# A change to a kernel

A Trainium2 kernel in raw Bass. Each change is traced through the code before it is run; then its result is given, and at the end why.

## The inputs

From the reference program:

~~~python
D_MODEL = 1024
BATCH = 1
SEQ = 256
DEPTH = 2
HEAD_DIM = 64
ROPE_THETA = 10000.0
EPS = 1e-6
Q_BLOCK = 128
A_HEADS = 4
MOBA_BLOCK = 256
MOBA_TOPK = 3
B_HEADS = 8
B_KV_HEADS = 2
WINDOW = 128
C_HEADS = 4
C_HALF = HEAD_DIM // 2
N_BRANCH = 3
D_FF = 2816
CONV_W = 3
A_W = A_HEADS * HEAD_DIM
B_QW = B_HEADS * HEAD_DIM
B_KVW = B_KV_HEADS * HEAD_DIM
C_W = C_HEADS * HEAD_DIM
IN_SIZES = (A_W, A_W, A_W, B_QW, B_KVW, B_KVW, C_W, C_W, C_W, N_BRANCH * D_MODEL)
IN_COLS = sum(IN_SIZES)
SPLIT_POINTS = tuple(np.cumsum(IN_SIZES)[:-1].tolist())
DEPTH_2 = 4
N_MIXERS = 3
RET_HEADS = 4
RET_DK = D_MODEL // RET_HEADS
RET_DV = 2 * RET_DK
RET_CHUNK = 128
GN_EPS = 1e-5
LRU_WIDTH = (5 * D_MODEL) // 4
LRU_BLOCKS = 10
LRU_BLOCK_DIM = LRU_WIDTH // LRU_BLOCKS
CONV_WIDTH = 4
LRU_C = 8.0
MLA_HEADS = 8
MLA_NOPE = 128
MLA_ROPE = 64
MLA_V = 128
MLA_Q_RANK = 384
MLA_KV_RANK = 256
ATTN_BLOCK = 128
D_FF_2 = 4 * D_MODEL
ROPE_BASE = 10000.0
LN_EPS = 1e-5
RMS_EPS = 1e-6
def setup_inputs(seed=0):
    out = dict(first_inputs(seed))
    for name, value in second_inputs(seed + 1).items():
        if name != "x":
            out[name + "_2"] = value
    return out
def setup_inputs(seed=0):
    import zlib
    import numpy as np
    out = dict(_drawn_inputs(seed))
    spreads = {}
    factors = {'qn_a': 8.0,
     'kn_a': 8.0,
     'qn_b': 8.0,
     'kn_b': 8.0,
     'sinks': 7.847,
     'qn_c': 4.759,
     'kn_c': 4.295,
     'subln': 4.365,
     'mlp_norm': 3.463,
     'conv_b': 5.791,
     'ret_gn_g_2': 8.0,
     'lru_conv_b_2': 8.0,
     'lru_b_a_2': 8.0,
     'lru_b_x_2': 8.0,
     'mla_q_norm_2': 8.0,
     'mla_kv_norm_2': 8.0,
     'mla_w_uq_2': 3.663}
    for name, (base, spread) in spreads.items():
        noise = np.random.default_rng([zlib.crc32(name.encode()), seed]).standard_normal(out[name].shape)
        drawn = base * np.exp(spread * noise) if base else spread * noise
        out[name] = __import__('jax').numpy.asarray(drawn.astype(out[name].dtype))
    for name, factor in factors.items():
        out[name] = (out[name] * factor).astype(out[name].dtype)
    return out
~~~

## The kernel

This version passes the check below. Parts that the changes do not touch are left out, as marked.

~~~python
from contextlib import ExitStack
import numpy as np
import concourse.bass as bass
from concourse import mybir
ALU = mybir.AluOpType
ACT = mybir.ActivationFunctionType
F32 = mybir.dt.float32
F32R = mybir.dt.float32r
I32 = mybir.dt.int32
AX = mybir.AxisListType.X
P = 128
S = 256
TT = S // P
D = 1024
DT = D // P
DEPTH = 2
ROWS_DMAS = 5 * DEPTH
HD = 64
EPS = 1e-6
LN_EPS = 1e-5
ALPHA = (2.0 * 4) ** 0.25
A_H, B_H, B_KV, C_H = 4, 8, 2, 4
# ... lines 23 to 39 left out
NBANK, NSUM = 8, 4
# ... lines 41 to 45 left out
C_SS64 = C_CC64 + TT * HD
C_CC32 = C_SS64 + TT * HD
# ... lines 48 to 60 left out
def shape_constants():
# ... lines 62 to 69 left out
    for dim, cc, ss in ((HD, C_CC64, C_SS64), (32, C_CC32, C_SS32)):
# ... lines 71 to 99 left out
class Ring:
# ... lines 101 to 104 left out
    def use(self, width, key=None, at=0):
        if key is not None:
            self.left[key] = [u for r, u in self.latest.items() if r >= width]
        self.width, self.at = width, at
# ... lines 109 to 119 left out
def plan():
    slots, banks, tabs, his = Ring(NSLOT), Ring(NBANK), Ring(1), Ring(1)
    banks.use(NSUM)
# ... lines 123 to 134 left out
    def head(name, weights, ns, out, keys, dmas=1):
        rows(name, 0)
        slot(weights, ns, dmas=dmas)
# ... lines 138 to 140 left out
    for L in range(DEPTH):
        head(f"n1{L}", f"w_in{L}", PAIRS[0], f"qkv{L}", [(6, tt) for tt in range(TT)])
        banks.use(NBANK)
# ... lines 144 to 151 left out
        bank(f"qk{L}", range(7))
        if L == 0:
            bank("par", [0])
        gate([3])
        bank(f"s{L}", range(4))
        gate([4, 5])
        bank(f"s{L}", range(4, 8))
        bank(f"pt{L}", range(4))
        bank(f"y{L}", [0])
        gate([6, 7])
        bank(f"s{L}", range(8, 12))
        bank(f"pt{L}", range(4, 8))
        bank(f"y{L}", [1])
        gate([8, 9])
        bank(f"s{L}", range(12, 16))
        bank(f"pt{L}", range(8, 12))
        bank(f"y{L}", [2])
        bank(f"s{L}", range(16, 20))
        gate([10])
        bank(f"pt{L}", [12, 13])
        bank(f"yt{L}", range(3), True)
        bank(f"y{L}", [3])
        gate([11])
        bank(f"pt{L}", [14, 15])
        bank(f"y{L}", [4])
        banks.use(NSUM, f"att{L}")
        slot(f"w_p{L}", [0])
        bank(f"m{L}", range(4))
        slot(f"w_p{L}", [1, 2])
        bank(f"m{L}", [4, 5])
        bank(f"yt{L}", [3], True)
        slot(f"w_p{L}", [3])
        bank(f"m{L}", [6, 8, 7, 9, 10, 11])
        for f in range(4):
            his.take(f"merged{L}", f)
        slot(f"w_out{L}", range(4))
        head(f"n2{L}", f"up{L}", [(0, i) for i in range(2)], f"uph{L}", range(TT), 2)
        bank(f"up{L}", [(0, 0)])
        his.take(f"hidb{L}", 0)
        for n in range(1, 11):
            slot(f"up{L}", [(n, 0), (n, 1)])
            bank(f"up{L}", [(n, 0)])
            if n == 1:
                bank(f"up{L}", [(0, 1)])
            bank(f"up{L}", [(n, 1)])
            if n < 9:
                slot(f"down{L}", [n])
            his.take(f"hidb{L}", n)
        slot(f"down{L}", range(9, 12))
    def mlp(n):
        head(f"ln{2 * n}", f"w1_{n}", range(2), f"w1h_{n}", range(TT))
        bank(f"w1_{n}", [0])
        his.take(f"hid{n}", 0)
        for s in range(2, 16):
            slot(f"w1_{n}", [s])
            bank(f"w1_{n}", [(s, j) for j in range(2)])
            if s == 2:
                bank(f"w1_{n}", [1])
            if s < 15:
                slot(f"w2_{n}", [s - 1])
        for s in range(1, 16):
            his.take(f"hid{n}", s)
        slot(f"w2_{n}", range(14, 17))
# ... lines 215 to 221 stand in the diff
            slot(k + "w", [c])
            bank(k + "w", [c])
        for c in (10, 12, 14):
            slot(k + "w", [c, c + 1])
            bank(k + "w", [(c, tt) for tt in range(TT)])
        tabs.take(k + "decay", 0, weight=16)
        bank(k + "s", range(4))
# ... lines 229 to 236 stand in the diff
        bank(k + "t", range(2, 8), True)
        slot(k + "wo", range(8))
    def layer_norm(n):
        tabs.take("ln", n, weight=32)
    retention(0)
    layer_norm(0)
    mlp(0)
    layer_norm(1)
    head("ln1", "lw", range(2), "lwh", range(TT))
    banks.use(NBANK)
    slot("lw", [2])
    bank("lw", [2, 0, 1])
    for c in (3, 4):
        slot("lw", [c])
        bank("lw", [c])
    tabs.take("lg", 0, weight=32)
    slot("lw", [5])
    bank("lw", [5])
    bank("lg", range(6))
    slot("lw", [6])
    bank("lw", [6])
    bank("lg", range(6, 10))
    banks.use(NSUM, "lru", 1)
    for c in range(7, 10):
        slot("lw", [c])
        bank("lw", [c])
    for g in range(3):
        his.take("lru", g)
    slot("lwo", range(5))
    layer_norm(2)
    mlp(1)
    layer_norm(3)
    rows("ln3", 0)
    slot("mw", [0, 1])
    bank("mw", [0])
    rows("ln3", 1)
    bank("mw", [1])
    banks.use(NBANK)
    slot("mw", [2], dmas=2)
    bank("mw", [2])
    bank("mc", [0, 1])
    bank("mk", [0])
    for f in range(5):
        his.take("mc", f)
    for i in range(4):
        slot("muq", [i], 3 * 2 * (NOPE + ROPE), dmas=4)
        bank("mq", ([0, 4], [1], [2, 5], [3])[i])
        if i == 0:
            bank("mc", [2])
    slot("mukv", range(2))
    bank("mkv", range(4))
    bank("ms", range(8))
    bank("mkv", [4, 6])
    bank("mp", range(4))
    bank("mkv", [5, 7])
    bank("my", range(2))
    bank("mp", range(4, 8))
    banks.use(NSUM, "mla")
    bank("mt", range(2), True)
    bank("my", range(2, 4))
    bank("mt", range(2, 4), True)
    slot("mwo", range(4))
    layer_norm(4)
# ... lines 300 to 306 left out
def build(nc, I, out):
    slots, banks, tabs, his = plan()
    with ExitStack() as ctx:
# ... lines 310 to 329 left out
        arena = sb("arena", 17408)
        zeros = sb("zeros", 512, dt=mybir.dt.bfloat16)
        bank = [ctx.enter_context(nc.psum_tensor(f"bank{r}", [P, 512], F32)) for r in range(NSUM)]
# ... lines 333 to 349 left out
        mt1 = area(0, 4, 512)
# ... lines 351 to 358 left out
        y1 = xn
# ... lines 360 to 363 left out
        cgv = area(0, 4, 2, S)
        sgl = area(2048, 4, S)
        hq = area(4096, 3, 2, S)
# ... lines 367 to 395 left out
        yT1 = parts(1, 0, 1, 2048, DT, S)
# ... lines 397 to 410 left out
        bank_full = [sem(f"bank_full{r}") for r in range(NBANK)]
        bank_read = [sem(f"bank_read{r}") for r in range(NBANK)]
        names = ("ident_loaded loaded gain_loaded pos_loaded x_loaded0 x_loaded1 rows_loaded grows_loaded tok_loaded zeroed angles_ready softplus_in softplus_exp lam_in lam_exp "
                 "x_squared var_ready std_ready xn_ready qk_squared qk_var qk_std c_scaled roped_ab roped_c "
                 "scores_max probs diff_ready yc_var yc_std yc_ready branches_added merge_added merged acc_full x_ready x_halves "
                 "conv_scaled silu_done hid_ready hid_used relu_done rot_out gn_var gn_std ro_gated "
                 "ry_ready lru_nl lru_gelu lru_exp lru_ratio lru_root lru_product lru_y mcT_ready ckv_squared ckv_var ckv_std cn_ready "
                 "mla_max mla_probs tab_full tab_free hi_out product_ready ln_mean ln_std ln_scaled trig_ready out_ready stored").split()
        V = {n: sem(n) for n in names}
# ... lines 420 to 422 left out
        class Splitter:
# ... lines 424 to 431 left out
            def through(self, u):
                self.upto(u.seq)
# ... lines 434 to 436 left out
        def _(sp):
# ... lines 438 to 463 left out
            for L in range(DEPTH):
# ... lines 465 to 496 left out
                put(slots[f"w_p{L}", 0], rows(of("w_pa"), 0))
                put(slots[f"w_p{L}", 1], rows(of("w_pb"), 0))
                put(slots[f"w_p{L}", 2], rows(of("w_pb"), 256))
                put(slots[f"w_p{L}", 3], rows(of("w_pc"), 0))
                for c in range(4):
                    put(slots[f"w_out{L}", c], rows(of("w_out"), c * 256))
# ... lines 503 to 607 left out
        def _(pe):
# ... lines 609 to 773 left out
            def down(name, s, hid0):
                pe.wait_ge(V["hid_ready"], hid0 + s)
                accumulate(slots[name, s], hidden(s), False, V["hid_used"])
# ... lines 777 to 787 left out
            pe.sem_inc(V["hid_used"], 1)
# ... lines 789 to 815 left out
            for L in range(DEPTH):
# ... lines 817 to 844 left out
                def probs(g, js, first, between=None):
# ... lines 846 to 857 left out
                    for j in range(nh):
                        in_sbuf(f"pt{L}", [js[j]])
                        for tt in range(TT):
                            if g == 0:
                                c = V1A + j * HD
                            elif g < 3:
                                c = V1B + (j % 2) * HD
                            else:
                                c = V1C + ((g - 3) * 2 + j) * HD
                            weighted(o[:, (tt * nh + j) * HD:(tt * nh + j + 1) * HD], pt1[:, g % 2, j, :],
                                     lambda k, c=c: v1[:, k, c:c + HD], tt,
# ... lines 869 to 895 left out
                def y_turned():
                    in_sbuf(f"y{L}", range(3))
                    for i in range(3):
                        transposes(banks[f"yt{L}", i], y1, 2 * i)
# ... lines 900 to 902 left out
                def merged(b, f):
                    ks = ((0, 1), (2, 3, 4, 5), (6, 7))[b]
                    o, end = open_bank(banks[f"m{L}", 4 * b + f])
                    for j in range(2):
                        for k in ks:
                            w, c = tall(slots[f"w_p{L}", k // 2].r), (2 * f + j) * P
                            product(o[:, j * S:(j + 1) * S], lambda i: w[i][:, k % 2, c:c + P],
                                    lambda i: yT1[i][:, k, :], k == ks[0], k == ks[-1],
                                    end if (j, k) == (1, ks[-1]) else None)
                in_sbuf(f"yt{L}", [0])
                arrived(slots[f"w_p{L}", 0])
                for f in range(4):
                    merged(0, f)
                freed(slots[f"w_p{L}", 0])
                in_sbuf(f"yt{L}", [1, 2])
                for c in (1, 2):
                    arrived(slots[f"w_p{L}", c])
# ... lines 920 to 922 left out
                transposes(banks[f"yt{L}", 3], y1, 6)
                merged(1, 2)
                in_sbuf(f"yt{L}", [3])
                arrived(slots[f"w_p{L}", 3])
                merged(2, 0)
                merged(1, 3)
                for c in (1, 2):
                    freed(slots[f"w_p{L}", c])
                for f in range(1, 4):
                    merged(2, f)
                freed(slots[f"w_p{L}", 3])
                sum_banks_left(f"att{L}")
                turned = rms_turned(f"n2{L}", 2 * L + 1)
                project(f"w_out{L}", 4, mrgs, lambda c: pe.wait_ge(V["merged"], L * 4 + (c + 1)), turned)
# ... lines 937 to 1144 left out
        def col(a, n=1):
            return stat[:, a:a + n]
# ... lines 1147 to 1153 left out
        Y_SSQ, Y_VAR, Y_STD, Y_R = 280, 288, 296, 304
# ... lines 1155 to 1161 left out
        def sm(g, k, tt=None, j=None):
# ... lines 1163 to 1198 left out
        def _(act):
# ... lines 1200 to 1208 left out
            for r in range(NBANK):
# ... lines 1210 to 1255 left out
            for L in range(DEPTH):
# ... lines 1257 to 1286 left out
                                last = A(o[:, tt, at:at + n], bank[u.r][:, c0:c0 + n], ACT.Copy)
                            last.then_inc(bank_read[u.r], 1)
                def gate(n):
                    u = banks[f"g{L}", n]
                    full(act, u)
                    copy(gat[:, 2 * n:2 * n + 2, :], bank[u.r][:, :].rearrange("p (a s) -> p a s", s=S), u,
                         func=ACT.Tanh, scale=0.5)
                def turned(js, g):
                    for i, j in enumerate(js):
                        u = banks[f"pt{L}", j]
                        full(act, u)
                        copy(pt1[:, g % 2, i, :], bank[u.r][:, 0:MAP], u)
                def gate_split(n):
                    weights.through(slots[f"w_in{L}", 9 + n])
                gate_split(3)
                gate(0)
                gate_split(4)
                gate(1)
                gate_split(5)
                gate(2)
                for i in range(0, 7, 2):
                    u = banks[f"qk{L}", i]
                    n = 2 if i < 6 else 1
                    full(act, u)
                    copy(qkT[:, 2 * i:2 * i + n, :], bank[u.r][:, 0:n * S].rearrange("p (a s) -> p a s", s=S), u)
                gate_split(6)
                gate(3)
                def softmax(g):
                    exps("scores_max", "probs", g, L * 5 + (g + 1), (HD if g < 3 else 32) ** -0.5, sc1,
                         g in (1, 2))
                gate_split(7)
                softmax(0)
                act.wait_ge(V["lam_in"], L + 1)
                A(col(LAM_E, 2), col(LAM, 2), ACT.Exp).then_inc(V["lam_exp"], 1)
                gate(4)
                gate_split(8)
                gate(5)
                turned((0, 1, 2, 3), 0)
                gate_split(9)
                softmax(1)
                gate(6)
                gate_split(10)
                gate(7)
                turned((4, 5, 6, 7), 1)
                gate_split(11)
                softmax(2)
                gate(8)
                weights.through(slots[f"w_p{L}", 0])
                gate(9)
                turned((8, 9, 10, 11), 2)
                softmax(3)
                weights.through(slots[f"w_p{L}", 1])
                gate(10)
                turned((12, 13), 3)
                softmax(4)
                for i in range(3):
                    hi_part(f"yt{L}", i, yT1)
                gate(11)
                turned((14, 15), 4)
                weights.through(slots[f"w_p{L}", 2])
                act.wait_ge(V["yc_var"], L + 1)
                A(col(Y_STD, 8), col(Y_VAR, 8), ACT.Sqrt).then_inc(V["yc_std"], 1)
                weights.through(slots[f"w_p{L}", 3])
                weights.through(slots[f"w_out{L}", 0])
# ... lines 1351 to 1356 stand in the diff
                for c in range(3):
                    weights.ahead(slots[f"w_out{L}", c])
                rms_norm(f"n2{L}", 2 * L + 1)
                weights.ahead(slots[f"w_out{L}", 3])
                back_copies(f"uph{L}", range(2))
                def step(s, n):
                    for gv in range(2):
                        weights.ahead(slots[f"up{L}", (s, gv)])
                        u = banks[f"up{L}", (s, gv)]
                        full(act, u)
                        for j in range(2):
                            f = gv * FFT + 2 * s + j
                            i = A(cgv[:, 2 * (s % 2) + j, gv, :], bank[u.r][:, j * S:(j + 1) * S], ACT.Identity,
                                  scale=par[:, L, PF_CW + 4 * FFT + f:PF_CW + 4 * FFT + f + 1], bias=par[:, L, PF_CB + f:PF_CB + f + 1])
                        i.then_inc(V["conv_scaled"], 1)
                        if gv:
                            evacuated(act, banks[f"up{L}", (s, 0)])
                            A(sgl[:, 2 * (s % 2):2 * (s % 2) + 2, :], cgv[:, 2 * (s % 2):2 * (s % 2) + 2, 0, :],
                              ACT.Silu).then_inc(V["silu_done"], 1)
                    if 0 < s < 9:
                        weights.ahead(slots[f"down{L}", s])
                    act.wait_ge(V["product_ready"], n + 1)
                    A(hid[0][:, s % 3, :, :], hq[:, s % 3, :, :], ACT.Copy).then_inc(V["hi_out"], 1)
                for s in range(11):
                    step(s, L * 11 + s)
                for s in (9, 10):
                    weights.ahead(slots[f"down{L}", s])
            def copies(name, k, dst, func=ACT.Copy):
                u = banks[name, k]
                full(act, u)
                copy(dst, bank[u.r][:, :].rearrange("p (a s) -> p a s", s=dst.shape[-1]), u, func=func)
            def layer_norm(n, last=False):
                roots_next()
                for tt in range(TT):
                    act.wait_ge(V["ln_mean"], 2 * n + tt + 1)
                    A(lnsq, xn[:, tt, :], ACT.Square, bias=col(LNEG + tt), accum_out=col(LSSQ + tt))
                    act.drain()
                    A(col(LSTD + tt), col(LSSQ + tt), ACT.Sqrt, scale=1.0 / D, bias=col(LEPS)).then_inc(V["ln_std"], 1)
                    if not last:
                        hi_rows(f"ln{n}", tt)
            def mlp(n):
                w1, w2 = f"w1_{n}", f"w2_{n}"
                def step(s, n):
                    weights.ahead(slots[w1, s])
                    if s < 2:
                        u = banks[w1, s]
                        full(act, u)
                        copy(hq[:, s % 3, :, :], bank[u.r][:, :].rearrange("p (a s) -> p a s", s=S), u, func=ACT.Relu)
                    if s > 1:
                        weights.ahead(slots[w2, s - 1])
                    if s > 2:
                        act.wait_ge(V["hid_used"], 1 + 16 + 13 * (n // 16) + s - 2)
                    act.wait_ge(V["product_ready"], 22 + n + 1)
                    A(hid[0][:, s % 3, :, :], hq[:, s % 3, :, :], ACT.Copy).then_inc(V["hi_out"], 1)
                back_copies(f"w1h_{n}", range(2))
                for s in range(16):
                    step(s, 16 * n + s)
                weights.ahead(slots[w2, 15])
            def project(name, n):
                for c in range(n - 1):
                    weights.ahead(slots[name, c])
            def retention(n):
                k = f"r{n}"
                def values(c):
# ... lines 1421 to 1601 left out
        def _(dve):
            T, TS, TTO = nc.vector.tensor_copy, nc.vector.tensor_scalar, nc.vector.tensor_tensor
            STT, RED = nc.vector.scalar_tensor_tensor, nc.vector.tensor_reduce
            def d():
                dve.drain()
# ... lines 1607 to 1611 left out
            def lo_part(name, k, o):
                u = banks[name, k]
                dve.wait_ge(V["hi_out"], his[name, k].uses + 1)
                k = k if isinstance(k, int) else k[1]
                TTO(o[1][:, 2 * k:2 * k + 2, :], bank[u.r][:, :].rearrange("p (a s) -> p a s", s=S),
                    f32(o[0][:, 2 * k:2 * k + 2, :]), ALU.subtract).then_inc(bank_read[u.r], 1)
# ... lines 1618 to 1635 left out
            def rstd(ssq, var, std, r, n, denom, eps, ready, rooted, count):
                TS(col(var, n), col(ssq, n), 1.0 / denom, eps, ALU.mult, ALU.add).then_inc(V[ready], 1)
# ... lines 1638 to 1640 left out
            def rms_norm(name, n):
                half = n % 2 * D
                for tt in range(TT):
# ... lines 1644 to 1647 left out
                    TS(col(N_VAR + tt), col(N_SSQ + tt), 1.0 / D, EPS, ALU.mult, ALU.add).then_inc(V["var_ready"], 1)
# ... lines 1649 to 1665 left out
            def masked_max(name, ms, sc, g, mask, scale, maxed, sink=None):
# ... lines 1667 to 1671 left out
                RED(sm(g, 0, 0), sc[:, g % 2, :, 0:P], AX, ALU.max)
                RED(sm(g, 0, 1), sc[:, g % 2, :, P:MAP], AX, ALU.max)
                d()
                if sink is None:
                    TS(sm(g, 1), sm(g, 0), -scale, None, ALU.mult).then_inc(V[maxed], 1)
                else:
                    TS(sm(g, 0), sm(g, 0), scale, None, ALU.mult)
# ... lines 1679 to 1682 left out
                    TS(sm(g, 1), sm(g, 0), -1.0, None, ALU.mult)
# ... lines 1684 to 1686 left out
            def lo_hidden(h, r):
                dve.wait_ge(V["hi_out"], h.uses + 1)
                TTO(hid[1][:, r, :, :], hq[:, r, :, :], f32(hid[0][:, r, :, :]), ALU.subtract)\
                    .then_inc(V["hid_ready"], 1)
            def angles(s):
# ... lines 1692 to 1697 left out
                if s == 1:
                    d()
                    TS(ang[:, 0:2, :], posf.rearrange("p (o s) -> p o s", o=1).to_broadcast([P, 2, S]),
                       con[:, C_INV:C_INV + 1], None, ALU.mult)
                    for i in (2, 3):
                        TS(ang[:, i, :], posf, con[:, C_INV + i - 1:C_INV + i], None, ALU.mult)
                if s == 2:
                    d()
                    TS(even, ang[:, 0:4:2, :], float(1 / (2 * np.pi)), 0.25, ALU.mult, ALU.add)
                    TS(odd, ang[:, 1:4:2, :], float(1 / (2 * np.pi)), 0.0, ALU.mult, ALU.add)
                if s in (3, 4):
                    d()
                    TS(rows, rows, turn if s == 3 else -turn, None, ALU.add)
# ... lines 1711 to 1714 left out
                if s == 8:
                    d()
                    TS(ang[:, 0:4:2, :], ang[:, 0:4:2, :], float(np.pi / 2), None, ALU.add)
                if s == 9:
                    d()
                    TS(rows, ang, 3.1415925, -3.1415925, ALU.min, ALU.max).then_inc(V["angles_ready"], 1)
            d()
            for L in range(DEPTH):
# ... lines 1723 to 1726 left out
                def heads(k, h0, nh, n, sq):
                    dve.wait_ge(V["qk_squared"], L * 3 + (k + 1))
                    for tt in range(TT):
                        RED(per_head(K_SSQ, h0, nh)[:, tt, :], sq[:, tt, :].rearrange("p (h n) -> p h n", n=n), AX,
                            ALU.add)
                    d()
                    TS(per_head(K_VAR, h0, nh), per_head(K_SSQ, h0, nh), 1.0 / n, EPS, ALU.mult, ALU.add)\
# ... lines 1734 to 1737 left out
                def gate_split(n):
                    weights.through(slots[f"w_in{L}", 9 + n])
                for i, c in enumerate(c for pair in PAIRS for c in pair):
# ... lines 1741 to 1747 left out
                    if i == 4:
                        heads(1, 0, 8, HD, tmab[0][:, :, 0:512])
                        scaled_heads(TTO, QA1, 0, 8, HD)
                    if i == 5:
                        d()
                        gained_heads(TTO, QA1, HD, ((T_QA, 4), (T_KA, 4)))
                    if i == 6:
                        d()
                        turned_heads(TTO, QA1, 8, HD, C_CC64, C_SS64, tmab)
                        d()
                        TTO(qkr[:, :, 0:512], tmab[0][:, :, 0:512], tmab[1][:, :, 0:512], ALU.add)
                    if i == 7:
                        heads(2, 8, 10, HD, sqb)
                        scaled_heads(TTO, QB1, 8, 10, HD)
                    if i == 8:
                        d()
                        gained_heads(TTO, QB1, HD, ((T_QB, 8), (T_KB, 2)))
                gate_split(3)
                d()
                turned_heads(TTO, QB1, 10, HD, C_CC64, C_SS64, tmab)
                d()
                for g in range(2):
                    o = qkr[:, :, 512:1024].rearrange("p t (j g n) -> p t j g n", g=2, n=HD)[:, :, :, g, :]
                    a, b = (tm[:, :, g * 256:(g + 1) * 256].rearrange("p t (j n) -> p t j n", n=HD)
# ... lines 1772 to 1784 left out
                def scores(g):
                    sink = (tokc[:, T_SINK:T_SINK + 8].rearrange("p (v g c) -> p g c v", v=2, g=2)[:, g - 1, :, :]
                            if g in (1, 2) else None)
                    masked_max(f"s{L}", range(4 * g, 4 * g + 4), sc1, g, band if g in (1, 2) else causal,
                               (HD if g < 3 else 32) ** -0.5, "scores_max", sink)
                def divisors(g):
# ... lines 1791 to 1796 left out
                    if g >= 3:
                        r = sm(g, 5).rearrange("p (h c) -> p h c", c=2)[:, :, 0]
                        TTO(r, sm(g, 2).rearrange("p (h c) -> p h c", c=2)[:, :, 0],
                            sm(g, 4).rearrange("p (h c) -> p h c", c=2)[:, :, 1], ALU.mult)
                        d()
                        TS(r, r, col(NLAM), None, ALU.mult)
                        d()
                        for tt in range(TT):
                            c0, c1 = tt * P, (2 * tt + 1) * P
                            for j in range(2):
                                p0, p1 = sc1[:, g % 2, 2 * j, c0:c1], sc1[:, g % 2, 2 * j + 1, c0:c1]
                                last = STT(out=p0, in0=p1, scalar=sm(g, 5, tt, 2 * j), in1=p0, op0=ALU.mult,
                                           op1=ALU.add)
                        last.then_inc(V["diff_ready"], 1)
                def values(g, js):
                    u, nh = banks[f"y{L}", g], len(js)
                    full(dve, u)
                    c = (0, 256, 512, 768, 896)[g]
                    for tt in range(TT):
                        r = sm(g, 4, tt)
                        if g >= 3:
                            r = r.rearrange("p (h c) -> p h c", c=2)[:, :, 0]
                        o = y1[:, tt, c:c + nh * HD].rearrange("p (h n) -> p h n", n=HD)
                        y = bank[u.r][:, tt * nh * HD:(tt + 1) * nh * HD].rearrange("p (h n) -> p h n", n=HD)
                        if g in (1, 2):
                            for v in range(2):
                                b = y1[:, tt, 256 + 256 * v + 128 * (g - 1):256 + 256 * v + 128 * g]
                                last = TTO(b.rearrange("p (h n) -> p h n", n=HD), y[:, v:4:2, :],
                                           spread(r, nh, HD)[:, v:4:2, :], ALU.mult)
                        else:
                            last = TTO(o, y, spread(r, nh, HD), ALU.mult)
                    last.then_inc(bank_read[u.r], 1)
                scores(0)
                T(col(SUBG + 32), con[:, C_LAM + L:C_LAM + L + 1])
                d()
                TTO(col(PROD, 64), tokc[:, T_L:T_L + 64], tokc[:, T_L + 64:T_L + 128], ALU.mult)
                TS(col(SUBG + 33), col(SUBG + 32), -1.0, 1.0, ALU.mult, ALU.add)
                d()
                RED(col(LAM, 2), col(PROD, 64).rearrange("p (a n) -> p a n", a=2), AX, ALU.add)\
                    .then_inc(V["lam_in"], 1)
                TS(tokc[:, T_SUB:T_SUB + 64], tokc[:, T_SUB:T_SUB + 64], col(SUBG + 33), None, ALU.mult)
                gate_split(7)
                divisors(0)
                scores(1)
                dve.wait_ge(V["lam_exp"], L + 1)
                TTO(col(NLAM), col(LAM_E + 1), col(LAM_E), ALU.subtract)
                d()
                TTO(col(NLAM), col(NLAM), col(SUBG + 32), ALU.subtract)
                gate_split(8)
                values(0, (0, 1, 2, 3))
                gate_split(9)
                divisors(1)
                scores(2)
                values(1, (4, 5, 6, 7))
                gate_split(11)
                divisors(2)
                scores(3)
                values(2, (8, 9, 10, 11))
                weights.through(slots[f"w_p{L}", 0])
                divisors(3)
                scores(4)
                values(3, (12, 13))
                divisors(4)
                for i in range(3):
# ... lines 1861 to 1874 stand in the diff
                    full(dve, u)
                    STT(out=(mt1 if b else mrg)[:, f, :],
                        in0=gat[:, 8 * b + 2 * f:8 * b + 2 * f + 2, :].rearrange("p a s -> p (a s)"), scalar=1.0,
# ... lines 1878 to 1884 stand in the diff
                for tt in range(TT):
                    TTO(yc[tt], yc[tt], spread(col(Y_R + 4 * tt, 4), 4, HD), ALU.mult)
                d()
                for tt in range(TT):
                    last = TTO(yc[tt], yc[tt], tokc[:, T_SUB:T_SUB + 64].rearrange("p (o n) -> p o n", o=1)
                               .to_broadcast([P, 4, HD]), ALU.mult)
                last.then_inc(V["yc_ready"], 1)
                gated(0, 2)
                gated(0, 3)
                weights.through(slots[f"w_p{L}", 3])
                def lo_merged(f):
                    dve.wait_ge(V["hi_out"], his[f"merged{L}", f].uses + 1)
# ... lines 1897 to 1920 stand in the diff
                rms_norm(f"n2{L}", 2 * L + 1)
                weights.ahead(slots[f"w_out{L}", 3])
                def step(s, n):
                    for gv in range(2):
                        weights.ahead(slots[f"up{L}", (s, gv)])
                        u = banks[f"up{L}", (s, gv)]
                        dve.wait_ge(V["conv_scaled"], n * 2 + (gv + 1))
                        for sh in (1, 2):
                            for j in range(2):
                                y = cgv[:, 2 * (s % 2) + j, gv, sh:S]
                                f = gv * FFT + 2 * s + j
                                i = STT(out=y, in0=bank[u.r][:, j * S:(j + 1) * S - sh],
                                        scalar=par[:, L, PF_CW + (2 - sh) * 2 * FFT + f:PF_CW + (2 - sh) * 2 * FFT + f + 1], in1=y,
                                        op0=ALU.mult, op1=ALU.add)
# ... lines 1935 to 1945 stand in the diff
                for s in range(11):
                    step(s, L * 11 + s)
                    if L == 0:
                        angles(s)
                for s in (9, 10):
                    weights.ahead(slots[f"down{L}", s])
            def copies(name, k, dst):
                u = banks[name, k]
                full(dve, u)
                T(dst, bank[u.r][:, :].rearrange("p (a s) -> p a s", s=dst.shape[-1])).then_inc(bank_read[u.r], 1)
            def layer_norm(n, last=False):
                dve.wait_ge(V["tab_full"], tabs["ln", n].fills)
                for tt in range(TT):
                    dve.wait_ge(V["acc_full"], 8 + 2 * n + tt + 1)
                    STT(out=xn[:, tt, :], in0=x[:, tt, :], scalar=ALPHA, in1=acc[:, tt, :], op0=ALU.mult, op1=ALU.add,
                        accum_out=col(LSUM + tt))
                    d()
                    TS(col(LNEG + tt), col(LSUM + tt), -1.0 / D, None, ALU.mult).then_inc(V["ln_mean"], 1)
                    d()
                    STT(out=x[:, tt, :], in0=xn[:, tt, :], scalar=col(LNEG + tt), in1=tab[:, 0:D], op0=ALU.add, op1=ALU.mult)
                    dve.wait_ge(V["ln_std"], 2 * n + tt + 1)
                    nc.vector.reciprocal(col(LR + tt), col(LSTD + tt))
                    d()
                    for h in range(HALVES):
                        c = slice(h * 512, (h + 1) * 512)
                        STT(out=x[:, tt, c], in0=x[:, tt, c], scalar=col(LR + tt), in1=tab[:, D + h * 512:D + (h + 1) * 512],
                            op0=ALU.mult, op1=ALU.add).then_inc(V["out_ready" if last else "ln_scaled"], 1)
                    if not last:
                        lo_rows(f"ln{n}", tt)
                dve.drain().then_inc(V["tab_free"], 1)
            def mlp(n):
                w1, w2 = f"w1_{n}", f"w2_{n}"
                def step(s):
                    if s != 2:
                        weights.ahead(slots[w1, s])
                    h = hq[:, s % 3, :, :]
                    if s < 2:
                        evacuated(dve, banks[w1, s])
                        TTO(h, h, h, ALU.mult).then_inc(V["product_ready"], 1)
                    else:
                        for j in range(2):
                            u = banks[w1, (s, j)]
                            full(dve, u)
                            RED(h[:, j, :], bank[u.r][:, :].rearrange("p (i s) -> p s i", i=2), AX, ALU.add)\
                                .then_inc(bank_read[u.r], 1)
                        d()
                        STT(out=h, in0=h, scalar=0.0, in1=h, op0=ALU.max, op1=ALU.mult).then_inc(V["product_ready"], 1)
                        if s == 2:
                            weights.ahead(slots[w1, s])
                    if s > 1:
                        weights.ahead(slots[w2, s - 1])
                    lo_hidden(his[f"hid{n}", s], s % 3)
                for s in range(16):
                    step(s)
                weights.ahead(slots[w2, 15])
            def project(name, n):
                for c in range(n - 1):
                    weights.ahead(slots[name, c])
            def softplus():
                TS(col(SPZ, LT), parg[:, G_LAM:G_LAM + LT], -1.0, None, ALU.mult)
                d()
                TTO(col(SPA, LT), parg[:, G_LAM:G_LAM + LT], col(SPZ, LT), ALU.max).then_inc(V["softplus_in"], 1)
                dve.wait_ge(V["softplus_exp"], 1)
                TS(col(SPZ2, LT), col(SPE, LT), 2.0, None, ALU.add)
# ... lines 2010 to 2016 left out
                TS(col(SPQ, LT), col(SPZ2, LT), 1 / 17, 1 / 15, ALU.mult, ALU.add)
                for n in (13, 11, 9, 7, 5, 3, 1):
# ... lines 2019 to 2021 left out
                    TS(col(SPQ, LT), col(SPQ, LT), 1 / n, None, ALU.add)
                d()
                TTO(col(SPQ, LT), col(SPQ, LT), col(SPZ, LT), ALU.mult)
                TS(col(SPE, LT), parg[:, G_LAM:G_LAM + LT], -1.0, 0.0, ALU.mult, ALU.max)
                d()
                TS(col(SPQ, LT), col(SPQ, LT), 8.0, None, ALU.mult)
                TS(col(SPE, LT), col(SPE, LT), 4.0, None, ALU.mult)
                TS(parg[:, G_BA:G_BA + 2 * LT], parg[:, G_BA:G_BA + 2 * LT], 0.5, None, ALU.mult)
# ... lines 2030 to 2053 left out
            def retention(n):
# ... lines 2055 to 2093 left out
                for h in range(RH):
# ... lines 2095 to 2103 left out
                    TS(col(LVAR, 2), col(MV, 4).rearrange("p (t c) -> p t c", c=2)[:, :, 1], LN_EPS, None, ALU.add)\
# ... lines 2105 to 2108 left out
                    for tt, u in enumerate(us):
                        TS(ro[:, tt, h * RDV:(h + 1) * RDV], bank[u.r][:, :], col(MV + 2 * tt), col(LR + tt),
# ... lines 2111 to 2212 left out
            def normed(i, c0, n):
                dve.wait_ge(V["ckv_squared"], i + 1)
                TS(col(C_VAR + 2 * i, 2), col(C_SSQ + 2 * i, 2), 1.0 / n, EPS, ALU.mult, ALU.add).then_inc(V["ckv_var"], 1)
# ... lines 2216 to 2218 left out
                for tt in range(TT):
                    last = TS(mcn[:, tt, c0:c0 + n], mc[:, tt, c0:c0 + n], col(C_R + 2 * i + tt), None, ALU.mult)
# ... lines 2221 to 2250 left out
                full(dve, u)
                T(mv[:, 1, g * 512:(g + 1) * 512], bank[u.r][:, :]).then_inc(bank_read[u.r], 1)
            def mla_out(g):
                for tt in range(TT):
                    u = banks["my", 2 * g + tt]
                    full(dve, u)
                    TTO(y2[:, tt, g * 512:(g + 1) * 512].rearrange("p (h n) -> p h n", n=P),
                        bank[u.r][:, :].rearrange("p (h n) -> p h n", n=P), spread(sm(g, 4, tt), 4, P), ALU.mult)\
                        .then_inc(bank_read[u.r], 1)
            def mla_divisors(g):
                dve.wait_ge(V["mla_probs"], g + 1)
                nc.vector.reciprocal(sm(g, 4), sm(g, 2))
                d()
            mla_max(0)
            mla_max(1)
            values_out(0)
            mla_divisors(0)
            for j in range(4):
                u = banks["mp", j]
                full(dve, u)
                T(pt2[:, 0, j, :], bank[u.r][:, 0:MAP]).then_inc(bank_read[u.r], 1)
            values_out(1)
            mla_out(0)
            weights.ahead(slots["muq", 3])
            mla_divisors(1)
            for i in range(2):
                lo_part("mt", i, yT2)
            mla_out(1)
            weights.ahead(slots["mukv", 0])
            weights.ahead(slots["mukv", 1])
            weights.ahead(slots["mwo", 0])
            for i in range(2, 4):
                lo_part("mt", i, yT2)
            for c in range(1, 3):
                weights.ahead(slots["mwo", c])
            layer_norm(4)
            weights.ahead(slots["mwo", 3])
            mlp(2)
            layer_norm(5)
            weights.ahead(slots["w2_2", 16])
            retention(1)
            layer_norm(6)
            weights.ahead(slots["r1wo", 7])
            mlp(3)
            layer_norm(7, True)
        @block.gpsimd
        def _(pool):
            TTO, T, TS = nc.gpsimd.tensor_tensor, nc.gpsimd.tensor_copy, nc.gpsimd.tensor_scalar
            for L in range(DEPTH):
                pool.wait_ge(V["c_scaled"], L + 1)
                pool.wait_ge(V["tok_loaded"], (L + 1) * (16 * 12))
                scaled_heads(TTO, QC1, 18, 16, 32)
                pool.drain()
                gained_heads(TTO, QC1, 32, ((T_QC, 8), (T_KC, 8)))
                pool.drain()
                turned_heads(TTO, QC1, 16, 32, C_CC32, C_SS32, tmc)
                pool.drain()
                TTO(qkr[:, :, 1152:1664], tmc[0], tmc[1], ALU.add).then_inc(V["roped_c"], 1)
                for f in range(4):
                    evacuated(pool, banks[f"m{L}", 4 + f])
                    TTO(mrg[:, f, :], mrg[:, f, :], mt1[:, f, :], ALU.add).then_inc(V["branches_added"], 1)
                def gated(s, n, used):
                    pool.wait_ge(V["hid_used"], used)
                    evacuated(pool, banks[f"up{L}", (s, 1)])
# ... lines 2315 to 2321 stand in the diff
                c, s = tm[:, 2 * (n % 2), :], tm[:, 2 * (n % 2) + 1, :]
                TTO(out1, c[:, 0:S], s[:, S:2 * S], ALU.subtract)
                TTO(out2, c[:, S:2 * S], s[:, 0:S], ALU.add).then_inc(V["rot_out"], 1)
            def retention(n):
                for c in range(8):
                    o = rq if c < 4 else rk
                    rotate(banks[f"r{n}w", c], (0, 11)[n] + c, rtm, o[:, 2 * (c % 4), :], o[:, 2 * (c % 4) + 1, :])
            retention(0)
            retention(1)
_INS = """x attn_norm w_in qn_a kn_a qn_b kn_b sinks qn_c kn_c lam_q1 lam_k1 lam_q2 lam_k2 subln w_pa w_pb w_pc
w_out mlp_norm w_up conv_w conv_b w_down positions_2 ret_w_in_2 ret_gn_g_2 ret_w_o_2 lru_w_in_2 lru_conv_w_2
lru_conv_b_2 lru_w_a_2 lru_b_a_2 lru_w_x_2 lru_b_x_2 lru_lam_2 lru_w_o_2 mla_w_in_2 mla_q_norm_2 mla_kv_norm_2
mla_w_uq_2 mla_w_ukv_2 mla_w_o_2 ln_g_2 ln_b_2 mlp_w1_2 mlp_w2_2""".split()
def kernel(**inputs):
    import concourse.bacc as bacc
    from concourse.bass_utils import run_bass_kernel_spmd
    nc = bacc.Bacc("TRN2", target_bir_lowering=False, num_devices=1, dynamic_dma_scratch_size=1024)
    arrays = {f"in_{n}": np.ascontiguousarray(inputs[n]) for n in _INS}
    arrays["in_consts"], arrays["in_decay"] = shape_constants()
    aps = {n[3:]: nc.dram_tensor(n, a.shape, mybir.dt.from_np(a.dtype), kind="ExternalInput").ap()
           for n, a in arrays.items()}
    out = nc.dram_tensor("out", (1, S, D), F32, kind="ExternalOutput").ap()
    build(nc, aps, out)
    r = run_bass_kernel_spmd(nc, [arrays], core_ids=[0])
    return r.results[0]["out"]
~~~

## The check

Each version is built for the chip and then run in the instruction-level simulator with its race detector on. The run must end, and the outputs must be finite and agree with the reference within bounds. A version can fail by a data race, a semaphore race, a deadlock, NaN or inf, wrong values, a read of memory that it has not written, or a refusal by the build. The simulator fills memory that was never written with NaN and refuses most reads of bytes that still belong to an earlier tile.

## Change 1, to the kernel above

~~~diff
--- before.py
+++ after.py
@@ -215,7 +215,7 @@
     def retention(n):
         k = f"r{n}"
         head("ln5" if n else "x0", k + "w", (8, 9), k + "w", [(8, tt) for tt in range(TT)])
-        banks.use(NBANK)
+        banks.use(NBANK, None, 0 if n else NBANK - 1)
         if n == 0:
             bank("par", [1])
         for c in range(8):
@@ -229,8 +229,7 @@
         for h in range(4):
             bank(k + "o", [2 * h, 2 * h + 1])
             if h == 3:
-                last = banks[k + "o", 7].r
-                banks.use(NSUM, k, last + 1 if last < NSUM else 0)
+                banks.use(NSUM, k)
                 bank(k + "t", range(2), True)
             slot(k + "w", [16 + 2 * h, 17 + 2 * h])
             bank(k + "w", [(16 + 2 * h, tt) for tt in range(TT)])
@@ -1351,6 +1350,8 @@
                 hi_part(f"yt{L}", 3, yT1)
                 weights.through(slots[f"w_out{L}", 1])
                 for f in range(4):
+                    if f > 1:
+                        weights.through(slots[f"w_out{L}", f])
                     act.wait_ge(V["merge_added"], L * 4 + (1 + f))
                     A(mrgs[0][:, 2 * f:2 * f + 2, :], mrg[:, f, :].rearrange("p (a s) -> p a s", s=S), ACT.Copy, scale=0.5)\
                         .then_inc(V["hi_out"], 1)
@@ -1861,14 +1862,7 @@
                     lo_part(f"yt{L}", i, yT1)
                 weights.through(slots[f"w_p{L}", 1])
                 values(4, (14, 15))
-                d()
-                yc = [y1[:, tt, 768:1024].rearrange("p (h n) -> p h n", n=HD) for tt in range(TT)]
-                for tt in range(TT):
-                    TTO(mt1[:, 3, tt * C_H * HD:(tt + 1) * C_H * HD], y1[:, tt, 768:1024], y1[:, tt, 768:1024], ALU.mult)
-                d()
-                RED(col(Y_SSQ, 8), mt1[:, 3, :].rearrange("p (h n) -> p h n", n=HD), AX, ALU.add)
-                d()
-                TS(col(Y_VAR, 8), col(Y_SSQ, 8), 1.0 / HD, EPS, ALU.mult, ALU.add).then_inc(V["yc_var"], 1)
+                weights.through(slots[f"w_p{L}", 2])
                 evacuated(dve, banks[f"g{L}", 11])
                 def gated(b, f):
                     u = banks[f"m{L}", 4 * b + f]
@@ -1878,7 +1872,14 @@
                         in1=bank[u.r][:, :], op0=ALU.add, op1=ALU.mult).then_inc(bank_read[u.r], 1)
                 gated(0, 0)
                 gated(0, 1)
-                weights.through(slots[f"w_p{L}", 2])
+                d()
+                yc = [y1[:, tt, 768:1024].rearrange("p (h n) -> p h n", n=HD) for tt in range(TT)]
+                for tt in range(TT):
+                    TTO(mt1[:, 3, tt * C_H * HD:(tt + 1) * C_H * HD], y1[:, tt, 768:1024], y1[:, tt, 768:1024], ALU.mult)
+                d()
+                RED(col(Y_SSQ, 8), mt1[:, 3, :].rearrange("p (h n) -> p h n", n=HD), AX, ALU.add)
+                d()
+                TS(col(Y_VAR, 8), col(Y_SSQ, 8), 1.0 / HD, EPS, ALU.mult, ALU.add).then_inc(V["yc_var"], 1)
                 dve.wait_ge(V["yc_std"], L + 1)
                 nc.vector.reciprocal(col(Y_R, 8), col(Y_STD, 8))
                 d()
@@ -1897,24 +1898,32 @@
                     STT(out=mrgs[1][:, 2 * f:2 * f + 2, :], in0=mrg[:, f, :].rearrange("p (a s) -> p a s", s=S),
                         scalar=0.5, in1=f32(mrgs[0][:, 2 * f:2 * f + 2, :]), op0=ALU.mult, op1=ALU.subtract)\
                         .then_inc(V["merged"], 1)
-                def added(f):
+                def gated_last(f):
                     dve.wait_ge(V["branches_added"], L * 4 + (1 + f))
                     gated(2, f)
+                def added(f):
+                    gated_last(f)
+                    summed(f)
+                def summed(f):
                     d()
                     TTO(mrg[:, f, :], mrg[:, f, :], mt1[:, f, :], ALU.add).then_inc(V["merge_added"], 1)
                 gated(1, 0)
                 gated(1, 1)
+                lo_part(f"yt{L}", 3, yT1)
                 weights.through(slots[f"w_out{L}", 0])
-                lo_part(f"yt{L}", 3, yT1)
                 gated(1, 2)
                 added(0)
                 gated(1, 3)
                 lo_merged(0)
                 weights.through(slots[f"w_out{L}", 1])
-                for f in range(1, 4):
-                    added(f)
-                    if f > 1:
-                        lo_merged(f - 1)
+                added(1)
+                gated_last(2)
+                lo_merged(1)
+                summed(2)
+                weights.through(slots[f"w_out{L}", 2])
+                lo_merged(2)
+                added(3)
+                weights.through(slots[f"w_out{L}", 3])
                 lo_merged(3)
                 for c in range(3):
                     weights.ahead(slots[f"w_out{L}", c])
@@ -1935,11 +1944,11 @@
                             if sh == 1:
                                 d()
                         i.then_inc(bank_read[u.r], 1)
-                    if s == 0:
-                        dve.wait_ge(V["hid_used"], 1 + 8 * L)
+                    if s == 10:
+                        dve.wait_ge(V["hid_used"], 9 + 8 * L)
                         dve.wait_ge(V["silu_done"], n + 1)
                         d()
-                        TTO(hq[:, 0, :, :], sgl[:, 0:2, :], cgv[:, 0:2, 1, :], ALU.mult).then_inc(V["product_ready"], 1)
+                        TTO(hq[:, 1, :, :], sgl[:, 0:2, :], cgv[:, 0:2, 1, :], ALU.mult).then_inc(V["product_ready"], 1)
                     if 0 < s < 9:
                         weights.ahead(slots[f"down{L}", s])
                     lo_hidden(his[f"hidb{L}", s], s % 3)
@@ -2315,7 +2324,7 @@
                     pool.wait_ge(V["silu_done"], n + 1)
                     TTO(hq[:, s % 3, :, :], sgl[:, 2 * (s % 2):2 * (s % 2) + 2, :],
                         cgv[:, 2 * (s % 2):2 * (s % 2) + 2, 1, :], ALU.mult).then_inc(V["product_ready"], 1)
-                for s in range(1, 11):
+                for s in range(10):
                     gated(s, L * 11 + s, 1 + 8 * L + max(s - 2, 0))
             def rotate(u, n, tm, out1, out2):
                 evacuated(pool, u)
~~~

### Trace

**Step 1. Hunks in order.**
- Plan, `retention`: `banks.use(NBANK, None, 0 if n else NBANK - 1)`. For n=0 the bank cursor starts at 7.
- Plan, h == 3: `banks.use(NSUM, k)`, so the cursor is always 0. Moves `t` and later banks.
- ACT: `weights.through(w_out f)` for f = 2, 3 inside the merge loop.
- DVE: the yc square, sum and variance block moves behind `gated(0,0)` and `gated(0,1)`. `through(w_p 2)` moves ahead of them. Touches `mt1[:,3]`, `Y_SSQ`, `Y_VAR`, `yc_var`.
- DVE: `added` is split into `gated_last` and `summed`. `lo_part(yt3)` moves before `through(w_out 0)`. `w_out 2` and `3` are split inside the sequence.
- DVE: the up product is done for s == 10 into `hq[:,1]`, no longer for s == 0 into `hq[:,0]`.
- Pool: `gated` runs s = 0..9 instead of 1..10.

**Step 2. Bank walk, retention(0).** The `take` lines are left out; a cursor stepping modulo the width is assumed. New: par→7, w0..w7→0..7, pairs 10/12/14→0..5, s→6,7,0,1. h0: o 2,3 and w 4,5. h1: o 6,7 and w 0,1. h2: o 2,3 and w 4,5. h3: o 6,7. Then the width is 4 and t0,t1→0,1.
For n=1 the cursor starts at 0 with no par, which gives the same numbers from w0 on. Its old expression had last=7, not below 4, hence 0. So n=1 keeps its allocation, and n=0 now equals it from w0 on. Previously n=0 had o7→0 and started t at 1. With cursor 0, the t tiles follow bank 0's and 1's h1 w tiles, and `left[k]` holds the occupants of 4..7, including o6 and o7. The engine code takes `u.r` from the plan, so no number is stale.

**Step 3. Can par land on bank 7 while it still holds acc?** Only four tensors are named `bank0..3` in the printed list; the upper banks evidently share storage with the sums. In plan order par follows `head(..., [(8, tt) ...])`. Those two projections contract over all of D for both row tiles, so they need finished x rows, which DVE computes after reading all of acc. PE reaches par after them if it keeps the plan's order; PE's own par line is left out. The earlier first upper-bank use, w3→4, rested on the same chain. Bank 0 now goes to w0 instead of par, and banks 1..3 to w1..w3 instead of w0..w2, so waits on the head tiles come no sooner. w7 follows par in bank 7, as it did in bank 0. Nothing printed breaks this.

**Step 4. yc block moved.** Who else uses `mt1[:,3]`? `gated(0,0)` and `gated(0,1)` write `mrg`, since b=0. The next writer is `gated(1,3)`, later on DVE. Pool reads `mt1[:,3]` only after `evacuated(banks m7)`, which is `gated(1,3)` itself. The y1 values from `values(4)` are read after the retained `d()`. Another `d()` separates the square from RED, and a third separates RED from TS. Same-engine read after write is therefore covered; the Trainium skill's VectorE page says two consecutive ops without a wait can see stale data, and these drains stand between them.

**Step 5. Does the later `yc_var` close a cycle?** ACT runs `through(w_p 2)`, waits for `yc_var`, then sets `yc_std`. DVE now needs w_p 2 and m0, m1 first. ACT handles w_p 2 before its wait. PE computes m0..m3 on banks 0..3 after yt0, with no need of yc. If w_p 2 reuses an old slot, its occupant is a w_in chunk, or at the tightest w_p 0, freed after m3. Then `yc_ready` releases `transposes(yt3)`. No cycle.

**Step 6. Merge sequence.** Width 4: m4→0, m5→1, yt3→2, m6→3, m8→0, m7→1, m9→2, m10→3, m11→0. `lo_part(yt3)` waits for `hi_out`. ACT raises it after `through(w_out 0)`, whose DVE half now comes later. Could ACT's w_out 0 need DVE's w_out 0? The Splitter body is left out. The lo half is a remainder of the hi half elsewhere (`lo_merged`, `lo_hidden`), so DVE follows ACT; DVE has already done w_p 3. Even a staging depth of one holds.

**Step 7. ACT loop against DVE.**
- f=0: ACT did w_out 1 and waits `merge_added` 4L+1, from `added(0)`. DVE `lo_merged(0)` then takes `hi_out`, followed by w_out 1.
- f=1: needs `added(1)`, which precedes `lo_merged(1)`.
- f=2: ACT does w_out 2, then waits 4L+3 from `summed(2)`. DVE gets there after `lo_merged(1)`, which f=1 has served.
- f=3: ACT does w_out 3, then waits 4L+4 from `added(3)`. DVE meets w_out 2 and `lo_merged(2)` first, both served.

Slots: with four slots, w_out 1 and 2 need w_p 1 and 2 freed, after m7 on bank 1, which `gated(1,1)` read. w_out 3 needs w_p 3 freed after m11 on bank 0, which needs m8 read in `added(0)`. m10 on bank 3 needs m6 read by `gated(1,2)`. All lie before the place that waits. Fewer slots would already have blocked ACT's unchanged w_out 0 before `hi_part(yt3)`.

**Step 8. Values in the merge.** `gated_last(2)` writes `mt1[:,2]`; `summed(2)` starts with `d()` and then adds. `lo_merged(2)` reads `mrg[:,2]` after the chain `merge_added`, ACT, `hi_out`. Same arithmetic as before.

**Step 9. up product, indices.** s=10: 10%3 = 1 gives `hq[:,1]`; 2*(10%2) = 0 gives `sgl[:,0:2]` and `cgv[:,0:2,1]`. All match. The wait 9+8L equals Pool's old 1+8L+max(8,0). Pool s=0 uses 1+8L, DVE's old wait. Pool operands are SBUF areas, legal for GpSimd.

**Step 10. `product_ready` has two incrementers.** Could DVE's s=10 increment satisfy ACT's s=9 wait, value 11L+10? DVE first waits `silu_done` ≥ n+1 with n=11L+10. ACT issues that silu in step 10, after its s=9 wait passed. So it is ordered. For L=1, Pool's s=0 waits `silu_done` 12, which ACT raises after it has passed `product_ready` 11. The later mlp waits start at 23 and all their increments are DVE's.

**Step 11. WAR and stalls.** ACT rewrites `cgv[0:2]` at s=2 only after `product_ready` for s=0 and s=1. Pool's first write of `hq[:,0]` waits for `bank_read` of up (0,1), a DVE increment behind all of DVE's attention work, and for ACT's silu. In L=1, DVE's `lo_hidden` of s=9 precedes that same increment. DVE's own conv writes of `cgv` are drained by `d()` before the s=10 product. Does the new `hid_used` wait on DVE stall a down that DVE must feed? DVE already stopped at `lo_hidden` 10, whose hi part hung on Pool's identical wait; `0 < s < 9` excludes any weight split between. Closed.

**Step 12. Weighing.** No fault is found. The riskiest access is par on bank 7 at the start of retention(0), ordered by the head projections that need x from acc. Next is the shared `product_ready`, closed by `dve.wait_ge(V["silu_done"], n + 1)`. The unseen Splitter and par placement leave some doubt. The forecast is a pass.

Verdict before the run: it passes the check (chance of passing: 85 in 100).

### Result

The version passed the check. It also gave the right result on a Trainium2 chip.

## Why change 1 passed

A near version failed with a data race:

~~~text
RaceCondition: Single-core race (core 0)
READ(arena) without proper synchronization with prior op WRITE(arena) which is DVE instruction #190, but this READ is only synchronized with DVE instructions through #189.
Prior Instruction I-16606 : DVE TensorScalarPtr wait:S[bank_full3]>=13 out=[dt.float32@arena_set+1024:[[17408, 128], [1, 512]]] in=[dt.float32@arena_set+16384:[[17408, 128], [1, 512]], 1, dt.float32@bank3_set:[[512, 128], [1, 512]]] op0=AluOpType.add reverse0=False op1=AluOpType.mult reverse1=False apply_transpose=False is_tensor_scalar_addr=False is_scalar_tensor_tensor=True is_tensor_tensor_scan=False negate_second_output=False  update:S[bank_read3]++1
[cut]
~~~

From that version to this one:

~~~diff
--- before.py
+++ after.py
@@ -1904,7 +1904,7 @@
                 def added(f):
                     gated_last(f)
-                    d()
                     summed(f)
                 def summed(f):
+                    d()
                     TTO(mrg[:, f, :], mrg[:, f, :], mt1[:, f, :], ALU.add).then_inc(V["merge_added"], 1)
                 gated(1, 0)
~~~

The place where it could most easily have broken is `mt1[:,2]`. The sequence calls `gated_last(2)`, `lo_merged(1)`, `summed(2)` directly, without `added`. `gated_last(2)` writes `mt1[:,2,:]` on DVE, and `summed(2)` reads it on DVE. The `d()` at the head of `summed` is the only thing that orders the two. The wait on `hi_out` in `lo_merged(1)` answers `added(1)`, which is earlier, so it does not cover this write.

The near version had that `d()` in `added`, between `gated_last(f)` and `summed(f)`. It protected f = 0, 1 and 3 and skipped f = 2. Its message fits: the prior write is a DVE op with add then mult into offset 1024 of the arena, which is `mt1` row 2 at 2 × 512, from bank 3, where m10 lies. DVE was synchronised only through #189, one short of #190. The cut message does not show the reader, which is likely the `TTO` in `summed(2)`.

The rule from the message is that order on the DVE queue does not finish an earlier write. The Trainium skill's VectorE page agrees that DVE read-after-write needs more than program order. It also reports that one intervening DVE op removed staleness in its measurements, and `lo_merged(1)` supplies one, so the checker is stricter here. The near version on a chip: not run.

The trace in hindsight. Step 8 decided it: "`summed(2)` starts with `d()` and then adds" is the line that the near version lacked. Step 6's count of m10 on bank 3 agrees with `bank3` in the message. Step 12 ranked par on bank 7 as the riskiest access and did not name `mt1[:,2]`.

Steps 2, 3, 5, 6 and 7 lean on left-out lines: the `take` code, PE's par line, the slot reuse, the Splitter body and the slot count. The pass in the simulator and the right result on the chip settle the doubts about par and the Splitter for this version.

To carry over. When a helper is split so that one caller runs its halves apart, check that the DVE drain between write and read sits in the half that every caller uses, or that waits in between cover that very write.
